# A change to a kernel

A Trainium2 kernel in Tile. Each change is traced through the code before it is run; then its result is given, and at the end why.

## The inputs

From the reference program:

~~~python
D_MODEL = 1024
BATCH = 1
SEQ = 512
DEPTH = 1
D_MIX = 2 * D_MODEL
SSD_INNER = D_MIX // 2
SSD_HEAD_DIM = 64
SSD_HEADS = SSD_INNER // SSD_HEAD_DIM
SSD_GROUPS = 2
SSD_HEADS_PER_GROUP = SSD_HEADS // SSD_GROUPS
SSD_STATE = 128
CONV_WIDTH = 4
CONV_DIM = SSD_INNER + 2 * SSD_GROUPS * SSD_STATE
CHUNK = 128
POOL_WINDOWS = (2, 4, 8, 16)
POOL_WIDTH = D_MIX - SSD_INNER
POOL_GROUP_DIM = POOL_WIDTH // len(POOL_WINDOWS)
IN_PROJ_DIM = SSD_INNER + CONV_DIM + SSD_HEADS + POOL_WIDTH
MEM_LEN = 256
XATTN_HEADS = 4
XATTN_HEAD_DIM = D_MODEL // XATTN_HEADS
D_FF = int(math.ceil((8 * D_MODEL / 3) / 256) * 256)
EPS = 1e-6
kernel_name = "hybrid_ssd_pool_xattn_block"
_drawn_inputs = setup_inputs
def setup_inputs(seed: int = 0) -> dict:
    key = jax.random.key(seed)
    ks = iter(jax.random.split(key, 32))
    f32 = jnp.float32
    def nrm(shape, fan_in):
        return jax.random.normal(next(ks), shape, f32) * (fan_in ** -0.5)
    def gain(shape):
        return 1.0 + 0.02 * jax.random.normal(next(ks), shape, f32)
    L = DEPTH
    x = jax.random.normal(next(ks), (BATCH, SEQ, D_MODEL), f32)
    mem = jax.random.normal(next(ks), (BATCH, MEM_LEN, D_MODEL), f32)
    dt0 = jnp.exp(jax.random.uniform(next(ks), (L, SSD_HEADS), f32, math.log(1e-3), math.log(1e-1)))
    dt_bias = dt0 + jnp.log(-jnp.expm1(-dt0))
    a_log = jnp.log(jax.random.uniform(next(ks), (L, SSD_HEADS), f32, 1.0, 16.0))
    return {
        "x": x,
        "mem": mem,
        "mix_norm": gain((L, D_MODEL)),
        "w_in": nrm((L, D_MODEL, IN_PROJ_DIM), D_MODEL),
        "conv_w": nrm((L, CONV_WIDTH, CONV_DIM), CONV_WIDTH),
        "conv_b": 0.02 * jax.random.normal(next(ks), (L, CONV_DIM), f32),
        "dt_bias": dt_bias,
        "a_log": a_log,
        "d_skip": gain((L, SSD_HEADS)),
        "ssd_norm": gain((L, SSD_INNER)),
        "pool_w": nrm((L, len(POOL_WINDOWS), POOL_GROUP_DIM, POOL_GROUP_DIM), POOL_GROUP_DIM),
        "pool_scale": gain((L, POOL_WIDTH)),
        "w_out_mix": nrm((L, D_MIX, D_MODEL), D_MIX),
        "xattn_norm": gain((L, D_MODEL)),
        "mem_norm": gain((L, D_MODEL)),
        "w_q": nrm((L, D_MODEL, D_MODEL), D_MODEL),
        "w_kv": nrm((L, D_MODEL, 2 * D_MODEL), D_MODEL),
        "w_o": nrm((L, D_MODEL, D_MODEL), D_MODEL),
        "ffn_norm": gain((L, D_MODEL)),
        "w_gate_up": nrm((L, D_MODEL, 2 * D_FF), D_MODEL),
        "w_down": nrm((L, D_FF, D_MODEL), D_FF),
        "final_norm": gain((D_MODEL,)),
    }
def setup_inputs(seed=0):
    import zlib
    import numpy as np
    out = dict(_drawn_inputs(seed))
    spreads = {}
    factors = {'mix_norm': 2.97,
     'conv_b': 3.505,
     'd_skip': 188.158,
     'ssd_norm': 5.442,
     'pool_scale': 5.763,
     'xattn_norm': 8.0,
     'mem_norm': 8.0,
     'ffn_norm': 5.067,
     'final_norm': 20.563}
    for name, (base, spread) in spreads.items():
        noise = np.random.default_rng([zlib.crc32(name.encode()), seed]).standard_normal(out[name].shape)
        drawn = base * np.exp(spread * noise) if base else spread * noise
        out[name] = __import__('jax').numpy.asarray(drawn.astype(out[name].dtype))
    for name, factor in factors.items():
        out[name] = (out[name] * factor).astype(out[name].dtype)
    return out
~~~

## The kernel

This version passes the check below. Parts that the changes do not touch are left out, as marked.

~~~python
from contextlib import ExitStack
import concourse.bass as bass
import concourse.tile as tile
from concourse import mybir
from concourse._compat import with_exitstack
F32 = mybir.dt.float32
F32R = mybir.dt.float32r
AF = mybir.ActivationFunctionType
ALU = mybir.AluOpType
AX = mybir.AxisListType
P = 128
S = 512
DM = 1024
KT = DM // P
NC = 4
# ... lines 16 to 24 left out
CHUNKS = [("g", b, ks, 512) for b in range(5) for ks in ((0, 1), (2, 3))] + [("g", 5, (0, 1, 2, 3), 256)]
# ... lines 26 to 30 left out
SPEC = [
# ... lines 32 to 46 left out
    "U:5.1", "U:5.2 Y:4.0", "U:5.5", "U:5.6 Y:4.1", "U:5.3", "U:5.7", "U:5.4 G",
# ... lines 48 to 50 left out
def hybrid_block(ctx: ExitStack, tc: tile.TileContext, a: dict, out: bass.AP,
# ... lines 52 to 54 left out
    wraw = ctx.enter_context(tc.tile_pool(name="wraw", bufs=wb[0]))
    whi_p = ctx.enter_context(tc.tile_pool(name="whi", bufs=wb[1]))
# ... lines 57 to 65 left out
    def T(base, dt=F32, n=512):
        return act.tile([P, n], dt, tag="a", name=nm("t_" + base))
    def PS(base):
        return psum.tile([P, 512], F32, tag="ps", name=nm(base))
# ... lines 70 to 73 left out
    def col(i, rows=None):
        return vec[:, i:i + 1] if rows is None else vec[rows, i:i + 1]
# ... lines 76 to 80 left out
    nc.vector.memset(ones, 1.0 / DM)
# ... lines 82 to 95 left out
        nc.tensor.matmul(ps, whi, xhi, start=start, stop=False)
        nc.tensor.matmul(ps, whi, xlo, start=False, stop=False)
        nc.tensor.matmul(ps, wlo, xhi, start=False, stop=stop)
    def proj(ps, w, xs, n=P):
# ... lines 100 to 104 left out
    def split_into(hi, lo, src, scale=None):
        if scale is None:
            nc.scalar.copy(hi, src)
            nc.vector.tensor_tensor(out=lo, in0=src, in1=hi.bitcast(F32), op=ALU.subtract)
        else:
            nc.scalar.activation(hi, src, AF.Identity, scale=scale)
            nc.vector.scalar_tensor_tensor(out=lo, in0=src, scalar=scale, in1=hi.bitcast(F32),
                                           op0=ALU.mult, op1=ALU.subtract)
    def split(base, src, scale=None, n=512):
        hi, lo = T(base + "h", F32R, n), T(base + "l", F32R, n)
        split_into(hi, lo, src, scale)
        return hi, lo
    units = {}
    ready = {}
    def add_unit(key, ap, n):
        units[key] = (ap, n)
    def load_strassen(key):
# ... lines 122 to 134 left out
        elif f == 2:
            sw[c, 2] = plain("12", "m2")
        elif f == 4:
            sw[c, 4] = plain("22")
        elif f == 7 or f == 5 and (c, 5) not in sw:
            sw[c, f] = plain("21")
            nc.gpsimd.dma_start(sw[c, f][:, :n], quad("11" if f == 7 else "22"), accum_op=ALU.add)
        ready[key] = None
    def load_unit(key):
# ... lines 144 to 148 left out
        ready[key] = raw
    def split_unit(key):
        n = units[key][1]
        raw = ready[key]
        if key[0] == "s":
            c, f = key[1:]
            if f == 6 and (c, 6) not in sw:
                sw[c, 6] = sw.pop((c, 1))
                nc.vector.tensor_tensor(out=sw[c, 6][:, :n], in0=sw[c, 6][:, :n], in1=sw[c, 5][:, :n], op=ALU.add)
                yield
            if f == 3:
                sw[c, 3] = sw.pop((c, 2))
                add = nc.vector.tensor_tensor(out=sw[c, 3][:, :n], in0=sw[c, 3][:, :n], in1=sw[c, 6][:, :n], op=ALU.add)
                if sw[c, "drained"] is not None:
                    after(add, sw[c, "drained"])
# ... lines 164 to 167 left out
        if key[0] == "s" and f == (6 if CHUNKS[c][0] == "d" else 5):
            sw[c, "drained"] = st["first rest"] if f == 6 else st.get("drained")
        nc.scalar.copy(hi[:, :n], raw[:, :n])
        yield
        nc.vector.tensor_tensor(out=lo[:, :n], in0=raw[:, :n], in1=hi.bitcast(F32)[:, :n], op=ALU.subtract)
        ready[key] = (hi, lo)
        if key[0] == "s" and f == 2 and CHUNKS[c][:2] != ("g", 5):
# ... lines 175 to 177 left out
            nc.gpsimd.dma_start(sw[c, 6][:, :n], sw[c, 5][:, :n], accum_op=ALU.add)
        yield
    def after(later, earlier):
        tc.add_manual_dep(later.ins, earlier.ins.name,
                          mybir.DependencyInfo(mybir.DependencyClass.NoSync, mybir.DependencyReason.DATA),
                          reason="order on one engine")
# ... lines 184 to 189 left out
    def splits(dsts, names, srcs, scale=None):
        out_ = []
        for (b, n), src in zip(names, srcs):
            hi = T(b + "h", F32R, n)
            if scale is None:
                nc.scalar.copy(hi, src)
            else:
                nc.scalar.activation(hi, src, AF.Identity, scale=scale)
            out_.append(hi)
        yield
        for key, (b, n), src, hi in zip(dsts, names, srcs, out_):
            lo = T(b + "l", F32R, n)
            if scale is None:
                nc.vector.tensor_tensor(out=lo, in0=src, in1=hi.bitcast(F32), op=ALU.subtract)
            else:
                nc.vector.scalar_tensor_tensor(out=lo, in0=src, scalar=scale, in1=hi.bitcast(F32),
                                               op0=ALU.mult, op1=ALU.subtract)
# ... lines 207 to 216 left out
    for c, (_, _, pairs, width) in enumerate(CHUNKS):
        for f in (1, 2, 3, 4, 5, 6, 7):
            add_unit(("s", c, f), None, len(pairs) * width)
    sw = {}
    st = {}
# ... lines 222 to 225 left out
    def slot(*items):
        slots.append([i for i in items if i is not None])
    count = {}
    class Rms:
        def __init__(self, base, acc, n=512, o=0, parts=True):
            self.base, self.acc, self.n, self.o, self.parts = base, acc, n, o, parts
        def split(self, full=KT):
            n = self.n
            assert count[self.acc] == full, "the sum of squares is not complete"
            self.src = src = st[self.acc][:, self.o:self.o + n]
            if self.parts:
                hi, lo = T(self.base + "h", F32R, n), T(self.base + "l", F32R, n)
                last = nc.scalar.copy(hi, src)
                self.src = [hi, lo]
            else:
                last = st[self.acc, "sq"]
            self.pre = nc.scalar.preload_act_table_set("natural_log_exp_and_others")
            after(self.pre, last)
            yield
            if self.parts:
                nc.vector.tensor_tensor(out=lo, in0=src, in1=hi.bitcast(F32), op=ALU.subtract)
# ... lines 247 to 254 left out
        def post(self):
            n, base, ps = self.n, self.base, self.ps
            y = T(base + "y", n=n)
            ln = nc.scalar.activation(y, ps[:, :n], AF.Ln, bias=eps)
            after(ln, self.pre)
            nc.scalar.activation(y, y, AF.Exp, scale=-0.5)
            yield
            t = T(base + "t", n=n)
            nc.vector.scalar_tensor_tensor(out=t, in0=ps[:, :n], scalar=eps, in1=y, op0=ALU.add, op1=ALU.mult)
            nc.vector.scalar_tensor_tensor(out=t, in0=t, scalar=-0.5, in1=y, op0=ALU.mult, op1=ALU.mult)
            nc.vector.scalar_tensor_tensor(out=t, in0=t, scalar=1.5, in1=y, op0=ALU.add, op1=ALU.mult)
            st[base,] = t
    def sq_acc(name, src, n=512):
        count[name] = count.get(name, 0) + 1
        if count[name] == 1:
            st[name] = T(name, n=n)
            nc.scalar.activation(st[name], src, AF.Square)
        else:
            sq = T("sq", n=n)
            st[name, "sq"] = nc.scalar.activation(sq, src, AF.Square)
            nc.vector.tensor_tensor(out=st[name], in0=st[name], in1=sq, op=ALU.add)
# ... lines 276 to 281 left out
        it.ps = PS(name)
        return it.ps
    rms1 = Rms("r1", "xacc", parts=False)
    def i_start(its):
        it = Item(keys=["dt"] + [k for i in its[1:] for k in i.keys])
        def prep():
            xt = {}
            for kind, i in [(t[0], int(t[1])) for t in start.split()]:
# ... lines 290 to 292 left out
                elif kind == "w":
                    load_unit(it.keys[i])
                elif kind in "hH":
                    ap, n = units[it.keys[i]]
                    if kind == "h":
                        ready[it.keys[i]] = wraw.tile([P, 1024], F32, tag="raw", name=nm("raw"))
                    c = slice(0, n // 2) if kind == "h" else slice(n // 2, n)
                    nc.sync.dma_start(ready[it.keys[i]][:, c], ap[:, c])
# ... lines 301 to 303 left out
            for kind, i in [(t[0], int(t[1])) for t in start.split()]:
                if kind == "x":
                    st["xg"][i] = split("xg", xt[i], col(V_MIX + i))
                elif kind == "w":
                    drain(split_unit(it.keys[i]))
                elif kind in "hH":
                    n = units[it.keys[i]][1]
                    if kind == "h":
                        raws[i] = ready[it.keys[i]]
                        ready[it.keys[i]] = (whi_p.tile([P, 1024], F32R, tag="hi", name=nm("whi")),
                                             wlo_p.tile([P, 1024], F32R, tag="lo", name=nm("wlo")))
                    c = slice(0, n // 2) if kind == "h" else slice(n // 2, n)
                    hi, lo = ready[it.keys[i]]
                    split_into(hi[:, c], lo[:, c], raws[i][:, c])
                elif kind == "q":
                    sq_acc("xacc", xt[i])
                elif kind == "r":
# ... lines 321 to 323 left out
        def mm():
# ... lines 325 to 329 left out
            for t in smm.split():
# ... lines 331 to 336 left out
                whi, wlo = ready[it.keys[u]]
                mm3(pss[u][0:n, :], whi[:, k * n:(k + 1) * n], wlo[:, k * n:(k + 1) * n],
                    st["xg"][k][0], st["xg"][k][1], k == 0, k == KT - 1)
        it.prep, it.mm = prep, mm
        return it
    def i_norm(*ks):
        def prep():
# ... lines 344 to 353 left out
            if KT - 1 in ks:
                st["decb"], dl = st["decay"]
                nc.scalar.activation(st["decb"], dl, AF.Exp)
        return Item(prep=prep)
    def i_dt():
        it = Item()
        def post():
# ... lines 361 to 363 left out
            R = slice(0, 96)
# ... lines 365 to 369 left out
            nc.vector.tensor_scalar(out=xr[R], in0=xr[R], scalar1=bias, scalar2=0.0, op0=ALU.add, op1=ALU.max)
            e = T("dte")
            nc.scalar.activation(e[R], ax[R], AF.Exp, scale=-1.0)
            na = SM("na", [P, 1])
            nc.scalar.activation(na[R], col(V_ALOG, R), AF.Exp)
            yield
            u = T("dtu")
            nc.vector.tensor_scalar(out=u[R], in0=e[R], scalar1=1.0, scalar2=None, op0=ALU.add)
# ... lines 378 to 380 left out
            nc.vector.scalar_tensor_tensor(out=e[R], in0=u[R], scalar=1.0, in1=e[R],
                                           op0=ALU.subtract, op1=ALU.subtract)
            nc.vector.tensor_tensor(out=l[R], in0=l[R], in1=e[R], op=ALU.subtract)
            dt = T("dt")
            nc.vector.tensor_tensor(out=dt[R], in0=l[R], in1=xr[R], op=ALU.add)
# ... lines 386 to 388 left out
            nc.vector.tensor_tensor_scan(acs[R], smask[R], adt[R], 0.0, ALU.mult, ALU.add)
            d_acs = dram.tile([H, S], F32, name="d_acs")
            d_last = dram.tile([H, NC], F32, name="d_last")
            last = SM("last", [P, NC])
            nc.vector.tensor_copy(last[R], acs[R].rearrange("p (c l) -> p c l", l=P)[:, :, P - 1])
            nc.sync.dma_start(d_acs, acs[32:48, :])
            nc.sync.dma_start(d_last, last[32:48, :])
# ... lines 396 to 404 left out
            for c in range(NC):
                cs = slice(c * P, (c + 1) * P)
                nc.scalar.activation(ex[64:96, cs], acs[64:96, cs], AF.Exp, scale=-1.0,
                                     bias=last[64:96, c:c + 1])
# ... lines 409 to 411 left out
        it.post = post
        return it
    def i_tok():
        it = Item()
# ... lines 416 to 424 left out
        it.mm, it.post = mm, post
        return it
    def i_xbc(i):
        m = XBC_ORDER[i]
        g = i // 6
        it = Item(keys=[("xbc", i)])
        def mm():
            proj(hold(it, "xbc"), ready[("xbc", i)], st["xg" if i < raw_n else "u"])
        def post():
# ... lines 434 to 436 left out
            nc.scalar.activation(y, xr, AF.Identity, scale=col(V_CW + 3 * 12 + m), bias=col(V_CB + m))
            yield
            for s in (1, 2, 3):
                nc.vector.scalar_tensor_tensor(out=y[:, s:], in0=xr[:, :S - s],
                                               scalar=col(V_CW + (3 - s) * 12 + m),
                                               in1=y[:, s:], op0=ALU.mult, op1=ALU.add)
# ... lines 443 to 446 left out
            elif i % 6 == 1:
# ... lines 448 to 451 left out
        it.mm, it.post = mm, post
        return it
    def i_btm(g):
        it = Item()
        def mm():
            pt = hold(it, "btm")
            for c in range(NC):
                cs = slice(c * P, (c + 1) * P)
                nc.tensor.transpose(pt[:, cs], st["Bf", g][:, cs], ident)
        def post():
            yield from splits([("Bt", g)], [("btm", 512)], [it.ps])
        it.mm, it.post = mm, post
        return it
    def i_cb(g):
        it = Item()
        def mm():
# ... lines 468 to 470 left out
            for c in range(NC):
                cs = slice(c * P, (c + 1) * P)
                mm3(ps[:, cs], bh[:, cs], bl[:, cs], ch[:, cs], cl[:, cs], True, True)
# ... lines 474 to 479 left out
        it.mm, it.post = mm, post
        return it
    def i_tokens(g, c):
        it = Item()
        cs = slice(c * P, (c + 1) * P)
        def mm():
            pt = hold(it, "xst")
            for i in range(4):
                nc.tensor.transpose(pt[:, i * P:(i + 1) * P], st["xs", 4 * g + i][:, cs], ident)
# ... lines 489 to 500 left out
        it.mm, it.post = mm, post
        return it
    def i_states(g, c):
        it = Item()
        cs = slice(c * P, (c + 1) * P)
        def mm():
            bh, bl = st["Bt", g]
            xh, xl = st["xd", g, c]
            mm3(hold(it, "st"), bh[:, cs], bl[:, cs], xh, xl, True, True)
        def post():
# ... lines 511 to 513 left out
            else:
# ... lines 515 to 517 left out
                nc.vector.tensor_tensor(out=f, in0=f, in1=it.ps, op=ALU.add)
# ... lines 519 to 521 left out
        it.mm, it.post = mm, post
        return it
    def load_abc(j):
        ts_ = []
        for q in range(2):
            t = T("abc")
            nc.sync.dma_start(t, st["d_acs"][2 * j + q:2 * j + q + 1, :].broadcast_to([P, S]))
            ts_.append(t)
# ... lines 530 to 533 left out
        st["abc", j] = ts_
        st["E", j] = E
    def i_pair(j, load=None):
        g, i = j // 4, j % 4
        it = Item()
        js = slice(i * P, (i + 1) * P)
        def prep():
            tok = st["tok"]
            if load is not None:
# ... lines 543 to 547 left out
            for q in range(2):
# ... lines 549 to 552 left out
                for c in range(NC):
                    cs = slice(c * P, (c + 1) * P)
                    if q in dact:
                        nc.scalar.activation(D[:, cs], abc[:, cs], AF.Relu, scale=-1.0,
                                             bias=tok[:, c, 32 + h:33 + h])
                    else:
                        nc.vector.tensor_scalar(out=D[:, cs], in0=abc[:, cs], scalar1=tok[:, c, 32 + h:33 + h],
                                                scalar2=0.0, op0=ALU.subtract, op1=ALU.min)
            yield
            nc.scalar.activation(E, E, AF.Exp)
            for q in range(2):
                nc.scalar.activation(Ds[q], Ds[q], AF.Exp, scale=-1.0 if q in dact else 1.0)
# ... lines 565 to 572 left out
            for q in range(2):
                nc.vector.tensor_tensor(out=ml[:, :, q, :], in0=Mv[q], in1=mh.bitcast(F32)[:, :, q, :],
                                        op=ALU.subtract)
                yield
            it.mh, it.ml, it.E = mh, ml, E
        def mm():
# ... lines 579 to 581 left out
            for c in range(1, NC):
                ph, pl = st["pr", g, c]
                cs = slice(c * P, (c + 1) * P)
                mm3(it.po[:, (c - 1) * P:c * P], ph[:, js], pl[:, js], ch[:, cs], cl[:, cs], True, True)
            it.pd = psum.tile([P, 1024], F32, tag="pd", name=nm("pd"), bufs=1)
            for c in range(NC):
                xh, xl = st["xc", g, c]
                mm3(it.pd[:, c * 256:(c + 1) * 256], xh[:, js], xl[:, js],
                    mh[:, c].rearrange("p q l -> p (q l)"), ml[:, c].rearrange("p q l -> p (q l)"), True, True)
        def post():
            y = T("y")
            xs = st["xs", j]
            for q in range(2):
                rows = slice(64 * q, 64 * q + 64)
                nc.vector.scalar_tensor_tensor(
                    out=y[rows].rearrange("p (c l) -> p c l", l=P),
                    in0=xs[rows].rearrange("p (c l) -> p c l", l=P),
                    scalar=col(V_DSK + j, rows),
                    in1=it.pd[rows].rearrange("p (c q l) -> p c q l", q=2, l=P)[:, :, q, :],
                    op0=ALU.mult, op1=ALU.add)
                yield
            nc.vector.tensor_tensor(out=it.E, in0=it.po[:, 0:384], in1=it.E, op=ALU.mult)
            nc.vector.tensor_tensor(out=y[:, P:], in0=y[:, P:], in1=it.E, op=ALU.add)
            st["y", j] = y
        it.prep, it.mm, it.post = prep, mm, post
        return it
    def i_z(j):
        it = Item(keys=[("z", j)])
        def mm():
            proj(hold(it, "z"), ready[("z", j)], st["u"])
# ... lines 612 to 615 left out
        it.mm, it.post = mm, post
# ... lines 617 to 629 left out
    def i_v(m):
        it = Item(keys=[("v", m)])
        def mm():
            proj(hold(it, "v"), ready[("v", m)], st["u"])
        def post():
# ... lines 635 to 637 left out
            if w == 2:
                nc.scalar.activation(v, it.ps, AF.Copy, scale=0.5)
                yield
                nc.vector.tensor_tensor(out=d[:, 1:], in0=v[:, :S - 1], in1=v[:, 1:], op=ALU.subtract)
                nc.vector.memset(d[:, 0:1], 0.0)
            else:
# ... lines 644 to 646 left out
                nc.vector.tensor_tensor_scan(sm[:, :w], v[:, :w], zeros[:, :w], 0.0, ALU.add, ALU.add)
                nc.vector.tensor_tensor_scan(sm[:, w:], v[:, w:], v[:, :S - w], sm[:, w - 1:w], ALU.add, ALU.subtract)
                nc.vector.tensor_tensor(out=d[:, :w - 1], in0=sm[:, :w - 1], in1=vec[:, V_RC:V_RC + w - 1],
                                        op=ALU.mult)
                nc.vector.tensor_tensor(out=d[:, :w - 1], in0=d[:, :w - 1], in1=v[:, :w - 1], op=ALU.subtract)
                nc.vector.scalar_tensor_tensor(out=d[:, w - 1:], in0=sm[:, w - 1:], scalar=1.0 / w,
                                               in1=v[:, w - 1:], op0=ALU.mult, op1=ALU.subtract)
            yield
            yield from splits([("pd", m)], [("pd", 512)], [d])
        it.mm, it.post = mm, post
        return it
    def i_pool(g):
        it = Item(keys=[("pw", g // 2)] if g % 2 == 0 else [])
        def mm():
            wh, wl = ready[("pw", g // 2)]
            it.ps = []
            for dt in range(2):
                ps = PS("po")
                it.ps.append(ps)
                for kt in range(2):
                    o = (g % 2) * 512 + kt * 256 + dt * P
                    xh, xl = st["pd", 2 * g + kt]
                    mm3(ps, wh[:, o:o + P], wl[:, o:o + P], xh, xl, kt == 0, kt == 1)
# ... lines 670 to 674 left out
        it.mm, it.post = mm, post
        return it
    def i_op(m):
        it = Item(keys=[("op", m)])
# ... lines 679 to 681 left out
        def mm():
            proj(hold(it, "op"), ready[("op", m)], [st["pg", k] for k in range(8)])
        def post():
            nc.vector.tensor_tensor(out=it.x, in0=it.x, in1=it.ps, op=ALU.add)
            st["hp", m] = it.x
        it.prep, it.mm, it.post = prep, mm, post
# ... lines 688 to 691 left out
    def i_os(m):
        it = Item(keys=[("os", m)])
        def mm():
            proj(hold(it, "os"), ready[("os", m)], [st["yg", k] for k in range(8)])
        def post():
            t = mul("ot", it.ps, st["ry",])
            h = st["hp", m]
            nc.vector.tensor_tensor(out=h, in0=h, in1=t, op=ALU.add)
# ... lines 700 to 704 left out
        it.mm, it.post = mm, post
# ... lines 706 to 718 left out
        it = Item()
# ... lines 720 to 731 left out
        it.mm, it.post = rmsm.mm, post
# ... lines 733 to 735 left out
    def mem_forms(i, even, odd):
        a_, b_ = slice(0, P), slice(P, MEM)
        w = T("vx")
        w5, w7, w6, w4 = [w[:, P * n:P * n + P] for n in range(4)]
        nc.vector.tensor_tensor(out=w5, in0=even[:, a_], in1=even[:, b_], op=ALU.subtract)
        nc.vector.tensor_tensor(out=w7, in0=odd[:, b_], in1=even[:, b_], op=ALU.subtract)
        nc.vector.scalar_tensor_tensor(out=w6, in0=w5, scalar=-1.0, in1=odd[:, b_], op0=ALU.mult, op1=ALU.subtract)
        nc.vector.scalar_tensor_tensor(out=w4, in0=w6, scalar=-1.0, in1=odd[:, a_], op0=ALU.mult, op1=ALU.subtract)
        yield
        hi, lo = split("vx", w)
        for n, f in enumerate((5, 7, 6, 4)):
            st["X", "mn", f, i] = hi[:, P * n:P * n + P], lo[:, P * n:P * n + P]
        for f, k, o in ((1, 0, a_), (2, 1, a_), (3, 1, b_)):
            st["X", "mn", f, i] = tuple(t[:, o] for t in st["mn"][2 * i + k])
    def i_k(h):
        it = Item(keys=[("k", 2 * h), ("k", 2 * h + 1)])
        def mm():
            it.ps = [PS("k") for _ in range(2)]
            for d in range(2):
                wh, wl = ready[("k", 2 * h + d)]
                for k in range(KT):
                    ws = slice(k * P, (k + 1) * P)
                    both = st["mn both"][k]
                    nc.tensor.matmul(it.ps[d], wh[:, ws], both, start=k == 0, stop=False, skip_group_check=True)
                    nc.tensor.matmul(it.ps[d][:, 0:MEM], wl[:, ws], both[:, 0:MEM], start=False, stop=k == KT - 1,
                                     skip_group_check=True)
        def post():
            t, u = T("kr"), T("kf")
            for d in range(2):
                ds_ = slice(d * MEM, (d + 1) * MEM)
                nc.scalar.copy(t[:, ds_], it.ps[d][:, MEM:])
                nc.vector.tensor_tensor(out=u[:, ds_], in0=it.ps[d][:, 0:MEM], in1=t[:, ds_], op=ALU.add)
            yield
            yield from splits([("kT", h)], [("kT", 512)], [u])
        it.mm, it.post = mm, post
        return it
    def i_v2(f):
        it, _, _ = product("v", 0, f, None)
        def post():
# ... lines 775 to 778 left out
            elif f in (2, 3):
                t = st["v", 1 if f == 2 else 6]
                nc.vector.tensor_tensor(out=t, in0=t, in1=ps, op=ALU.add)
                yield from splits([("V", int(f == 3), 0)], [("V", 512)], [t])
            elif f == 7:
                t = st["v", 5]
                nc.vector.scalar_tensor_tensor(out=t, in0=t, scalar=-1.0, in1=ps, op0=ALU.mult, op1=ALU.subtract)
                yield from splits([("V", 1, 1)], [("V", 512)], [t])
            else:
                t = T("vu")
                nc.scalar.activation(t, ps, AF.Copy, scale=-1.0)
                yield from splits([("V", 0, 1)], [("V", 512)], [t])
            yield
        it.post = post
        return it
    def i_q(m):
        it = Item(keys=[("q", m)])
        def mm():
            proj(hold(it, "q"), ready[("q", m)], [st["hg", k] for k in range(8)])
        def post():
            yield from splits([("q", m)], [("q", 512)], [it.ps])
        it.mm, it.post = mm, post
        return it
    def i_r2t():
        it = Item()
# ... lines 804 to 812 left out
        it.mm, it.post = mm, post
        return it
    def i_score(h):
        it = Item()
        def mm():
            kh, kl = st["kT", h]
            it.ps = []
            for b in range(2):
                ps = PS("sc")
                it.ps.append(ps)
                for c in (2 * b, 2 * b + 1):
                    cs = slice(c * P, (c + 1) * P)
                    for d in range(2):
                        qh, ql = st["q", 2 * h + d]
                        ds_ = slice(d * MEM, (d + 1) * MEM)
                        mm3(ps[:, (c % 2) * MEM:(c % 2) * MEM + MEM], qh[:, cs], ql[:, cs],
                            kh[:, ds_], kl[:, ds_], d == 0, d == 1)
        def post():
# ... lines 831 to 833 left out
            for b in range(2):
                pv = it.ps[b].rearrange("p (c m) -> p c m", m=MEM)
                mx = SM("mx", [P, 2])
                nc.vector.tensor_reduce(out=mx, in_=pv, axis=AX.X, op=ALU.max)
                nb = SM("nb", [P, 2])
                nc.vector.scalar_tensor_tensor(out=nb, in0=mx, scalar=-1.0, in1=sc[:, 2 * b:2 * b + 2],
                                               op0=ALU.mult, op1=ALU.mult)
                ssum = SM("ssum", [P, 2])
                p = T("p")
                for ci in range(2):
                    nc.scalar.activation(p[:, ci * MEM:(ci + 1) * MEM], pv[:, ci, :], AF.Exp,
                                         scale=sc[:, 2 * b + ci:2 * b + ci + 1], bias=nb[:, ci:ci + 1],
                                         accum_out=ssum[:, ci:ci + 1])
                yield
                rs = SM("rs", [P, 2])
                nc.vector.reciprocal(rs, ssum)
                for ci in range(2):
                    nc.vector.tensor_scalar(out=p[:, ci * MEM:(ci + 1) * MEM], in0=p[:, ci * MEM:(ci + 1) * MEM],
                                            scalar1=rs[:, ci:ci + 1], scalar2=None, op0=ALU.mult)
                st["p", h].append(p)
        it.mm, it.post = mm, post
        return it
    def i_ptr(h):
        it = Item()
        def mm():
            it.ps = [PS("pT") for _ in range(2)]
            for mt in range(2):
                for c in range(NC):
                    o = (c % 2) * MEM + mt * P
                    nc.tensor.transpose(it.ps[mt][:, c * P:(c + 1) * P], st["p", h][c // 2][:, o:o + P], ident)
        def post():
            yield from splits([("P", h, mt) for mt in range(2)], [("P", 512)] * 2, it.ps)
        it.mm, it.post = mm, post
        return it
    def i_pv(h):
        it = Item()
        def mm():
            it.ps = []
            for d in range(2):
                ps = PS("o")
                it.ps.append(ps)
                o = (h % 2) * 256 + d * P
                for mt in range(2):
                    vh, vl = st["V", mt, h // 2]
                    xh, xl = st["P", h, mt]
                    mm3(ps, vh[:, o:o + P], vl[:, o:o + P], xh, xl, mt == 0, mt == 1)
        def post():
            yield from splits([("o", 2 * h + d) for d in range(2)], [("o", 512)] * 2, it.ps)
        it.mm, it.post = mm, post
        return it
    def i_o(m):
        it = Item(keys=[("o", m)])
        def mm():
            proj(hold(it, "wo"), ready[("o", m)], [st["o", k] for k in range(8)])
        def post():
            h = st["h1", m]
            nc.vector.tensor_tensor(out=h, in0=h, in1=it.ps, op=ALU.add)
            yield
            i, c = m // 2, m % 2
            if c == 0:
                st["F", i] = T("fa"), T("fb")
            for k in range(2):
                nc.scalar.activation(st["F", i][k][:, 256 * c:256 * c + 256], h[:, 256 * k:256 * k + 256],
                                     AF.Identity, scale=col(V_FFN + m))
            yield
            if c == 1:
                yield from forms("fg", i, *st["F", i])
        it.mm, it.post = mm, post
        return it
    BANK = {1: "A", 6: "A", 7: "A", 4: "A", 5: "B", 3: "B", 2: "C"}
    def product(stage, block, f, part):
        x = {"g": "fg", "d": "ff", "v": "mn"}[stage]
        tts = 1 if stage == "v" else 2
        chunks = [c for c, ch in enumerate(CHUNKS) if ch[0] == stage and ch[1] == block]
        pairs = [(c, i, n) for c in chunks for n, i in enumerate(CHUNKS[c][2])]
        width = CHUNKS[chunks[0]][3]
        begins, ends = part in (None, 0), part in (None, 1, 3)
        if part is not None:
            one = chunks[min(part, 1)]
            pairs = [p for p in pairs if p[0] == one]
            if part >= 2:
# ... lines 915 to 920 stand in the diff
                if bank == ("v", "A"):
                    st["vAB"] = psum.tile([P, 1024], F32, tag="pd", name=nm("vAB"), bufs=1)
                    st[bank] = [st["vAB"][:, 0:512]]
                elif bank == ("v", "B"):
                    st[bank] = [st["vAB"][:, 512:1024]]
                else:
                    st[bank] = [PS(stage + BANK[f]) for _ in range(tts)]
# ... lines 928 to 942 stand in the diff
        it, ends, width = product("g", b, f, part)
        def add(base, tt, k):
            g = st[base, tt][:, :width]
            st["drained"] = nc.vector.tensor_tensor(out=g, in0=g, in1=it.ps[tt], op=ALU.add)
            return g
        def gate(g, c):
            st["silu"] = nc.scalar.activation(g, g, AF.Silu, scale=st["r3",][:, c:c + 1])
        def post():
            if f in (1, 6, 5):
                for tt in range(2):
                    t = st["up"[f == 5] + str(f), tt] = T("gu")
                    nc.scalar.copy(t[:, :width], it.ps[tt])
            elif f in (2, 3):
                base, k = ("u1", 0) if f == 2 else ("u6", 1)
                gs = [add(base, tt, k) for tt in range(2)]
                yield
                yield from need("r3")
                for tt in range(2):
                    gate(gs[tt], 2 * k + tt)
                    st["gate", k, tt] = st[base, tt]
            elif f == 7:
                us = [add("p5", tt, 1) for tt in range(2)]
                yield
                for tt in range(2):
                    nc.vector.scalar_tensor_tensor(out=us[tt], in0=us[tt], scalar=st["nr3",][:, 2 + tt:3 + tt],
                                                   in1=st["gate", 1, tt][:, :width], op0=ALU.mult, op1=ALU.mult)
                    st["fft", b, 1, tt] = st["p5", tt]
            else:
                for tt in range(2):
                    g = st["gate", 0, tt][:, :width]
                    st["drained"] = nc.vector.scalar_tensor_tensor(
                        out=g, in0=it.ps[tt], scalar=st["nr3",][:, tt:tt + 1], in1=g, op0=ALU.mult, op1=ALU.mult)
                    st["fft", b, 0, tt] = st["gate", 0, tt]
            yield
        it.post = post if ends else None
        return it
    def i_turnff(b, i):
        it = Item()
        def mm():
            it.ps = psum.tile([P, 1024], F32, tag="pd", name=nm("ffT"), bufs=1)
            for k in (1, 0):
                for c in range(2):
                    for tt in range(2):
                        o = 512 * k + 256 * c + P * tt
                        nc.tensor.transpose(it.ps[:, o:o + P], st["fft", b, k, tt][:, (2 * i + c) * P:(2 * i + c + 1) * P],
                                            ident)
        def post():
            F = T("fa"), T("fb")
            for k in (1, 0):
                nc.scalar.copy(F[k], it.ps[:, 512 * k:512 * k + 512])
            yield
            yield from forms("ff", 2 * b + i, *F)
        it.mm, it.post = mm, post
        return it
    def forms(x, i, FA, FB):
        lo_, hi_ = slice(0, 256), slice(256, 512)
        def cast(base, src, w=None):
            h = T(base, F32R)
            nc.scalar.copy(h if w is None else h[:, w], src)
            return h
        def rest(dst, src, h):
            nc.vector.tensor_tensor(out=dst, in0=src, in1=h.bitcast(F32), op=ALU.subtract)
        H1 = cast("xh", FA)
        H4 = cast("xq", FB[:, hi_], lo_)
        M = T("x57")
        nc.vector.tensor_tensor(out=M[:, lo_], in0=FA[:, lo_], in1=FB[:, lo_], op=ALU.subtract)
        nc.vector.tensor_tensor(out=M[:, hi_], in0=FB[:, hi_], in1=FB[:, lo_], op=ALU.subtract)
        yield
        L1 = T("xl", F32R)
        st["first rest"] = nc.vector.tensor_tensor(out=L1, in0=FA, in1=H1.bitcast(F32), op=ALU.subtract)
        st["X", x, 1, i], st["X", x, 2, i] = (H1[:, lo_], L1[:, lo_]), (H1[:, hi_], L1[:, hi_])
        H2 = cast("xh", M)
        N = T("x64")
        nc.vector.scalar_tensor_tensor(out=N[:, lo_], in0=M[:, lo_], scalar=-1.0, in1=FB[:, hi_],
                                       op0=ALU.mult, op1=ALU.subtract)
        nc.vector.scalar_tensor_tensor(out=N[:, hi_], in0=N[:, lo_], scalar=-1.0, in1=FA[:, hi_],
                                       op0=ALU.mult, op1=ALU.subtract)
        yield
        H3 = cast("xh", N)
        L2 = T("xl", F32R)
        rest(L2, M, H2)
        st["X", x, 5, i], st["X", x, 7, i] = (H2[:, lo_], L2[:, lo_]), (H2[:, hi_], L2[:, hi_])
        yield
        rest(H4[:, hi_], FB[:, hi_], H4[:, lo_])
        st["X", x, 3, i] = H4[:, lo_], H4[:, hi_]
        L3 = T("xl", F32R)
        rest(L3, N, H3)
        st["X", x, 6, i], st["X", x, 4, i] = (H3[:, lo_], L3[:, lo_]), (H3[:, hi_], L3[:, hi_])
    def i_turn(r, c):
        it = Item()
        def mm():
            pt = hold(it, "hT")
            for i in range(4):
                nc.tensor.transpose(pt[:, i * P:(i + 1) * P], st["h1", 4 * r + i][:, c * P:(c + 1) * P], ident)
        def post():
            st["h", c, r] = T("hT")
            nc.scalar.copy(st["h", c, r], it.ps)
            if (r, c) == (0, 0):
                st["s3"] = small.tile([P, 32], F32, tag="s3", name="s3", bufs=1)
            nc.scalar.activation(T("sq"), st["h", c, r], AF.Square, accum_out=st["s3"][:, 4 * r + c:4 * r + c + 1])
            if (r, c) == (1, 3):
                yield
                v, y, w, p, n = [st["s3"][:, o:o + 4] for o in (8, 12, 16, 20, 24)]
                nc.vector.tensor_tensor(out=v, in0=st["s3"][:, 0:4], in1=st["s3"][:, 4:8], op=ALU.add)
                nc.vector.tensor_scalar(out=v, in0=v, scalar1=1.0 / DM, scalar2=EPS, op0=ALU.mult, op1=ALU.add)
                nc.scalar.activation(y, v, AF.Ln)
                nc.scalar.activation(y, y, AF.Exp, scale=-0.5)
                nc.vector.tensor_tensor(out=w, in0=v, in1=y, op=ALU.mult)
                nc.vector.tensor_tensor(out=w, in0=w, in1=y, op=ALU.mult)
                nc.vector.tensor_scalar(out=w, in0=w, scalar1=-0.5, scalar2=1.5, op0=ALU.mult, op1=ALU.add)
                nc.vector.tensor_tensor(out=p, in0=w, in1=y, op=ALU.mult)
                st["drained"] = nc.vector.tensor_scalar(out=n, in0=p, scalar1=-1.0, scalar2=None, op0=ALU.mult)
                st["nr3",], st["r3",] = n, p
        it.mm, it.post = mm, post
        return it
    INTO = {1: (0, 0, 1), 2: (0, 0, 1), 6: (0, 1, 1), 5: (1, 1, -1), 7: (1, 1, -1), 3: (0, 1, 1), 4: (1, 0, -1)}
    def i_down(p, f, part=None):
        it, ends, _ = product("d", p, f, part)
        def post():
            r, k, sign = INTO[f]
            last = p == 2
            if last and f == 2:
# ... lines 1065 to 1090 stand in the diff
        nc.vector.tensor_tensor(out=h, in0=h, in1=st["G"][0], op=ALU.mult)
    def i_gain():
        def prep():
            st["G"] = []
# ... lines 1095 to 1126 stand in the diff
    dt = i_dt()
    slot(i_start([dt, x0, x1]), Item(post=dt.post), Item(post=x0.post), Item(post=x1.post))
    def num(t):
        return [int(c) for c in t.split(".")]
    makers = {
        "x": i_xbc, "z": i_z, "v": i_v, "p": i_pool, "op": i_op, "os": i_os, "bt": i_btm, "cb": i_cb,
        "tk": i_tok, "n": i_norm, "ab": lambda j: Item(prep=lambda: load_abc(j)), "t": i_tokens, "s": i_states,
        "P": lambda j: i_pair(j, j + 1 if j < 7 else None), "g": i_gate,
        "ys": lambda: Item(prep=rmsy.split), "yr": lambda: rm(rmsy), "ml": i_memld, "mm": i_mem, "k": i_k,
        "r2": lambda: rm(rms2), "rt": i_r2t, "q": i_q, "S": i_score, "T": i_ptr, "V": i_v2, "vf": i_memforms, "O": i_pv,
        "o": i_o, "U": i_gu, "Y": i_turnff, "H": i_turn, "d": i_down, "G": i_gain,
    }
    for line in (spec or SPEC):
        its = []
        for tok_ in line.split():
            name, _, arg = tok_.partition(":")
            its.append(makers[name](*(num(arg) if arg else [])))
        slot(*its)
    plan = []
    need_ = []
    for sl in slots:
        for it in sl:
            plan.extend(it.keys)
        need_.append(len(plan))
    lead = len(slots[0][0].keys)
    plan = plan[lead:]
    lpos = spos = 0
    def advance(t):
        nonlocal lpos, spos
        want = need_[min(t, len(slots) - 1)] - lead
        while spos < want:
            while lpos < min(spos + (7 if plan[spos][0] == "s" else wb[0] - 1), len(plan)):
                load_unit(plan[lpos])
                lpos += 1
            yield from split_unit(plan[spos])
            spos += 1
    def begin(sl, phase):
        gens = []
        for it in sl:
            fn = getattr(it, phase)
            if fn is not None:
                gens.append((fn.__qualname__.split(".")[-3] + "." + phase, fn))
        return gens
    def run(fns):
        live = []
        for name, fn in fns:
            live.append((name, fn, None))
        first = True
        rounds = 0
        while live:
            rounds += 1
            assert rounds < 500, "an item waits for a value that no other item makes"
            nxt = []
            for name, fn, g in live:
                done = False
                if first:
                    g = fn()
                    if g is None:
                        done = True
                if not done:
                    try:
                        next(g)
                    except StopIteration:
                        done = True
                if dbg is not None:
                    dbg(nc, name, (), st)
                if not done:
                    nxt.append((name, fn, g))
            first = False
            live = nxt
    engs = {"p": mybir.EngineType.PE, "a": mybir.EngineType.Activation, "d": mybir.EngineType.DVE, "s": mybir.EngineType.SP}
    with tc.manual_schedule(engines={engs[e] for e in eng}) if eng else ExitStack():
        head = ExitStack()
        head.enter_context(tc.manual_schedule(engines={engs[e] for e in "ads" if e not in eng}))
        run(begin(slots[0], "prep"))
        for t in range(len(slots) + 1):
            if t == hu:
                head.close()
            work = []
            if t > 0:
# ... lines 1207 to 1213 left out
            if t < len(slots):
                for name, fn in begin(slots[t], "mm"):
                    fn()
                    if dbg is not None:
# ... lines 1218 to 1220 left out
def _pack(inp):
# ... lines 1222 to 1249 left out
    for c, (stage, b, pairs, n) in enumerate(CHUNKS):
        for q, (r, k) in enumerate(((0, 0), (0, 1), (1, 0), (1, 1))):
            for j, i in enumerate(pairs):
                src = {"d": lambda: wd[i, k, :, r], "v": lambda: wv2[i, k, :, r],
                       "g": lambda: wg[i, k, :, r, 512 * b:512 * b + n]}[stage]
# ... lines 1255 to 1280 left out
def kernel(**inputs):
# ... lines 1282 to 1288 left out
    out = nc.dram_tensor("out", (S, DM), F32, kind="ExternalOutput").ap()
# ... lines 1290 to 1293 left out
~~~

## The check

Each version is built for the chip and then run in the instruction-level simulator with its race detector on. The run must end, and the outputs must be finite and agree with the reference within bounds. A version can fail by a data race, a semaphore race, a deadlock, NaN or inf, wrong values, a read of memory that it has not written, or a refusal by the build. The simulator fills memory that was never written with NaN and refuses most reads of bytes that still belong to an earlier tile. Tile gives a tile its slot at its first write; tiles of one tag take their slots in the order in which the code first writes them, while other ready work may be reordered; a deadlock over slots is found when the kernel is built.

## Change 1, to the kernel above

~~~diff
--- before.py
+++ after.py
@@ -915,6 +915,7 @@
                 pairs = pairs[part - 2:part - 1]
             chunks = [one] if part < 3 else []
         it = Item(keys=[("s", c, f) for c in chunks])
+        cut = stage == "d" and block == 2 and f == 4
         def mm():
             bank = (stage, BANK[f])
             if f in (1, 2, 5) and begins:
@@ -928,15 +929,16 @@
             it.ps = [t[:, :width] for t in st[bank]]
             for tt in range(tts):
                 ts_ = slice(tt * P, (tt + 1) * P)
-                first = f in (1, 2, 5) and begins
-                for c, i, n in pairs:
-                    wh, wl = ready[("s", c, f)]
-                    ws = slice(width * n, width * n + width)
-                    xh, xl = st["X", x, f, i]
-                    for p, w in ((xh, wh), (xl, wh), (xh, wl)):
-                        nc.tensor.matmul(it.ps[tt], p[:, ts_], w[:, ws], start=first,
-                                         stop=(c, i, n) == pairs[-1] and p is xh and w is wl, skip_group_check=True)
-                        first = False
+                for o, e in ((0, width // 2), (width // 2, width)) if cut and tt else ((0, width),):
+                    first = f in (1, 2, 5) and begins
+                    for c, i, n in pairs:
+                        wh, wl = ready[("s", c, f)]
+                        ws = slice(width * n + o, width * n + e)
+                        xh, xl = st["X", x, f, i]
+                        for p, w in ((xh, wh), (xl, wh), (xh, wl)):
+                            nc.tensor.matmul(it.ps[tt][:, o:e], p[:, ts_], w[:, ws], start=first,
+                                             stop=(c, i, n) == pairs[-1] and p is xh and w is wl, skip_group_check=True)
+                            first = False
         it.mm = mm
         return it, ends, width
     def i_gu(b, f, part=None):
@@ -1065,26 +1067,50 @@
                 st["pre"] = nc.scalar.preload_act_table_set("natural_log_exp_and_others")
                 after(st["pre"], st["silu"])
             for tt in range(2):
-                h = st["h", 2 * k + tt, r]
-                st["drained"] = nc.vector.tensor_tensor(out=h, in0=h, in1=it.ps[tt],
-                                                        op=ALU.add if sign > 0 else ALU.subtract)
-                if last and f in (2, 3, 7, 4):
-                    squares(2 * k + tt, r)
-                if last and f == 2:
-                    gain(tt)
-                if last and f == 4:
-                    final([tt])
+                c = 2 * k + tt
+                h = st["h", c, r]
+                for half in (slice(0, 256), slice(256, 512)) if last and f == 4 and tt else (slice(0, 512),):
+                    d = nc.vector.tensor_tensor(out=h[:, half], in0=h[:, half], in1=it.ps[tt][:, half],
+                                                op=ALU.add if sign > 0 else ALU.subtract)
+                    st["drained"] = d
+                    if last and f in (7, 4):
+                        queue("DVE", d)
+                    if last and f in (2, 3, 7, 4):
+                        squares(c, r, half)
+                    if last and f == 4 and tt and half.start == 0:
+                        scale(3, 1)
+                        chain(0)
+                if last and f in (2, 3):
+                    gain(c)
+                if last and f == 7:
+                    chain(c)
+                    scale(c, 0)
             if last and f == 7:
-                gain(2)
-                gain(3)
-                final([2, 3])
+                scale(2, 1)
+            if last and f == 4:
+                st["half"]()
+                chain(1)
+                scale(0, 0)
+                scale(1)
             yield
         it.post = post if ends else None
         return it
-    def squares(c, r):
-        if (c, r) == (0, 0):
+    tail = {}
+    def queue(engine, ins):
+        if engine in tail:
+            after(ins, tail[engine])
+        tail[engine] = ins
+    def squares(c, r, half):
+        if "s4" not in st:
             st["s4"] = small.tile([P, 32], F32, tag="s4", name="s4", bufs=1)
-        nc.scalar.activation(T("sq"), st["h", c, r], AF.Square, accum_out=st["s4"][:, 4 * r + c:4 * r + c + 1])
+        o = 20 if (c, r, half.start) == (1, 1, 0) else 4 * r + c
+        sq = nc.scalar.activation(T("sq")[:, half], st["h", c, r][:, half], AF.Square, accum_out=st["s4"][:, o:o + 1])
+        if r:
+            queue("ACT", sq)
+        if o == 20:
+            q = st["s4"][:, 1:2]
+            st["half"] = lambda: queue("DVE", nc.vector.scalar_tensor_tensor(
+                out=q, in0=st["s4"][:, o:o + 1], scalar=1.0 / DM, in1=q, op0=ALU.mult, op1=ALU.add))
     def gain(c):
         h, q = st["h", c, 0], st["s4"][:, c:c + 1]
         nc.vector.tensor_scalar(out=q, in0=q, scalar1=1.0 / DM, scalar2=EPS, op0=ALU.mult, op1=ALU.add)
@@ -1095,32 +1121,42 @@
             for r in range(2):
                 t = T("gain")
                 nc.sync.dma_start(t, a["fin"][:, 512 * r:512 * r + 512].broadcast_to([P, 512]))
+                nc.scalar.activation(t, t, AF.Copy, scale=-0.5)
                 st["G"].append(t)
         return Item(prep=prep)
-    def final(cs):
-        v, y, w, p = [st["s4"][:, o + cs[0]:o + cs[-1] + 1] for o in (4, 8, 12, 16)]
-        nc.vector.scalar_tensor_tensor(out=v, in0=v, scalar=1.0 / DM, in1=st["s4"][:, cs[0]:cs[-1] + 1],
-                                       op0=ALU.mult, op1=ALU.add)
+    def chain(c):
+        q, v, y, w, p = [st["s4"][:, o + c:o + c + 1] for o in (0, 4, 8, 12, 16)]
+        if c == 1:
+            queue("DVE", nc.vector.scalar_tensor_tensor(out=v, in0=v, scalar=1.0 / DM, in1=q, op0=ALU.mult, op1=ALU.add))
+        else:
+            nc.gpsimd.tensor_scalar(out=v, in0=v, scalar1=1.0 / DM, scalar2=q, op0=ALU.mult, op1=ALU.add)
         ln = nc.scalar.activation(y, v, AF.Ln)
         after(ln, st["pre"])
-        nc.scalar.activation(y, y, AF.Exp, scale=-0.5)
-        if len(cs) == 1:
-            nc.vector.scalar_tensor_tensor(out=w, in0=v, scalar=y, in1=y, op0=ALU.mult, op1=ALU.mult)
+        queue("ACT", ln)
+        queue("ACT", nc.scalar.activation(y, y, AF.Exp, scale=-0.5))
+        if c == 1:
+            scale(0, 1)
+            queue("DVE", nc.vector.scalar_tensor_tensor(out=w, in0=v, scalar=y, in1=y, op0=ALU.mult, op1=ALU.mult))
+            queue("DVE", nc.vector.scalar_tensor_tensor(out=p, in0=w, scalar=3.0, in1=y, op0=ALU.subtract, op1=ALU.mult))
         else:
-            nc.vector.tensor_tensor(out=w, in0=v, in1=y, op=ALU.mult)
-            nc.vector.tensor_tensor(out=w, in0=w, in1=y, op=ALU.mult)
-        nc.vector.tensor_scalar(out=w, in0=w, scalar1=-0.5, scalar2=1.5, op0=ALU.mult, op1=ALU.add)
-        nc.vector.tensor_tensor(out=p, in0=w, in1=y, op=ALU.mult)
-        for c in cs:
-            rows = slice(c * P, (c + 1) * P)
-            r_ = st["s4"][:, 16 + c:17 + c]
-            for r in range(2):
-                o = st["h", c, r]
-                if r == 0:
-                    nc.scalar.activation(o, o, AF.Copy, scale=r_)
-                else:
-                    nc.vector.scalar_tensor_tensor(out=o, in0=o, scalar=r_, in1=st["G"][1], op0=ALU.mult, op1=ALU.mult)
-                nc.sync.dma_start(out[rows, 512 * r:512 * r + 512], o)
+            nc.gpsimd.tensor_tensor(out=w, in0=v, in1=y, op=ALU.mult)
+            nc.gpsimd.tensor_tensor(out=w, in0=w, in1=y, op=ALU.mult)
+            nc.gpsimd.tensor_scalar(out=p, in0=w, scalar1=3.0, scalar2=y, op0=ALU.subtract, op1=ALU.mult)
+    def scale(c, *rs):
+        rows = slice(c * P, (c + 1) * P)
+        r_ = st["s4"][:, 16 + c:17 + c]
+        for r in rs or (0, 1):
+            o = st["h", c, r]
+            if r == 1:
+                queue("DVE", nc.vector.scalar_tensor_tensor(out=o, in0=o, scalar=r_, in1=st["G"][1],
+                                                            op0=ALU.mult, op1=ALU.mult))
+                nc.sync.dma_start(out[rows, 512:], o)
+            elif c < 2:
+                queue("ACT", nc.scalar.activation(o, o, AF.Copy, scale=r_))
+                (nc.scalar if c == 1 else nc.sync).dma_start(out[rows, 0:512], o)
+            else:
+                nc.gpsimd.tensor_scalar(out=o, in0=o, scalar1=r_, scalar2=None, op0=ALU.mult)
+                nc.sync.dma_start(out[rows, 0:512], o)
     def rm(r):
         return Item(mm=r.mm, post=r.post)
     x0, x1 = i_xbc(0), i_xbc(1)
~~~

### Trace

1. The hunks in order.
- `product`: adds `cut` (stage d, block 2, f 4) and splits the token-tile-1 matmuls into columns 0:256 and 256:512 of one PSUM bank.
- `i_down.post`: adds per half. It calls `gain` at f 2 and 3, `chain`/`scale` at f 7, and interleaves them at f 4.
- New `tail`/`queue`: same-engine order edges.
- `squares`: takes a half, uses column 20 of `s4`, and defines `st["half"]`.
- `i_gain`: scales both `G` tiles (tag "a") by -0.5 on ScalarE.
- `final` becomes `chain` and `scale`, with work on GpSimd and one output DMA from the scalar queue.

2. Split matmuls. For tt=0, `cut and tt` is 0, so the only pair is (0, width), the old loop. For tt=1 the pairs are (0,256) and (256,512), with `ws = slice(width * n + o, width * n + e)`. For n=1 that is 512:768, then 768:1024. Both halves cover the same contraction terms. Could the second half clear the first half's bits? `first = f in (1, 2, 5) and begins` is False for f=4, so no start flag is set. Bank A was opened at f=1 and all 512 columns carry a set bit. By the Trainium skill's PSUM page, a matmul without `first_mm` accumulates where the bit is set, and `last_mm` has no effect, so two stops are harmless. The split is sound.

3. Does VectorE read half 0 of the bank while TensorE writes half 1? The skill's PSUM page makes that a collision even on disjoint columns. All matmuls are traced in `mm`, before `post`, and Tile serialises same-bank pairs of two engines within a tensor. The read of `it.ps[tt][:, half]` therefore also waits for the later half's matmuls. That costs overlap but leaves no race.

4. Shapes in `post`. Unsplit items use `slice(0, 512)`. The old add took `h` (512 wide) with `it.ps[tt]`, so the d width is 512. For f=4, INTO gives r=1, k=0: tt=0 gives c=0 whole, and tt=1 gives c=1 in two halves. Together the halves cover h[1,1] once, with subtraction as before.

5. Does `gain` at f=3 come too early? It multiplies h[c,0] in place. Contributions to r=0 are f 1, 2 for k=0 and f 6, 3 for k=1. The order of the d items is left out, but the old code ran `gain(2)` at f=7 on completed values, so 3 precedes 7. If f=6 came after f=3, its add would land after the sum of squares even in the passing code, so 6 precedes 3. At f=3, c is 2 then 3, and each `squares(c, r, half)` reads h before `gain(c)` writes it. Tile keeps that order.

6. Columns of `s4` (32 wide): q 0..3, v 4..7, y 8..11, w 12..15, p 16..19, and new 20. `squares(1,1,0:256)` writes column 20. `squares(1,1,256:512)` has start 256, so it writes 4+1=5. (1,1) is squared only at f=4, always in two halves. `T("sq")[:, half]` leaves columns unwritten, but no code reads those tiles. `if "s4" not in st` first fires at f=2, c=0.

7. Is `o` in the lambda the right one? It is local to the call that defines it, value 20; the second call has its own frame. `st["half"]()` runs after both halves and gives q1 = s4[20]/1024 + q1. The q1 on the right was written by `gain(1)` at f=2 and includes EPS. `chain(1)` then forms v = s4[5]/1024 + q1, the full mean square. For c=0, 2, 3, `scalar1=1.0 / DM, scalar2=q` gives the same form, and each v column is written by `squares` before its chain.

8. Arithmetic. The old factor was y(1.5 - 0.5 v y²). The new p = (w - 3)y is -2 times that. `nc.scalar.activation(t, t, AF.Copy, scale=-0.5)` makes both G tiles -0.5 times the gain. r=0 takes G[0] in `gain` and then p; r=1 takes p and `G[1]`. Each product has one -2 and one -0.5, so the factor is restored exactly once on both halves.

9. Outputs. At f=7: (2,0), (3,0), (2,1). At f=4: (3,1), then inside `chain(1)` (0,1), then (0,0), and `scale(1)` with empty `rs` gives (1,0) and (1,1). That is eight distinct blocks, each once. p3 was made at f=7 before (3,1). `chain(0)` makes p0 before (0,1) and (0,0). p1 is made before `scale(1)`.

10. Do the order edges form a cycle? `queue` always points from an earlier-traced instruction to a later one. The f=4 VectorE order is d0, d1 half 0, scale(3,1), d1 half 1, half, v1, scale(0,1), w1, p1, scale(1,1). The ScalarE order is square 0, square 1 half 0, ln0, exp0, square 1 half 1, ln1, exp1, scale(0,0), scale(1,0). ln0 needs GpSimd's v0, which needs square 0. scale(3,1) needs exp3, earlier still. scale(0,1) needs p0, hence exp0. Every need points backwards, so these edges close no cycle. DVE and ACT edges each join one engine's instructions.

11. GpSimd operands. `v, q, y, w, p` and h are SBUF tiles, none PSUM, which the skill's PSUM page would forbid. The ops are `tensor_tensor` and `tensor_scalar`, all fp32, with scalars of [P,1]. Two mix an immediate first scalar with a pointer second. The Trainium skill does not say that GpSimd refuses this mix, so it remains a small build risk. Chained instructions work on the same partitions, so each core reads what it wrote itself, and Tile adds any waits needed.

12. ScalarE now waits for the G DMA in `i_gain.prep`. Could it sit in front of work that must free G's slot? If ScalarE is in manual order, the copy blocks later ScalarE work until the DMA has a tag "a" slot. Later tag "a" tiles already queue behind G's first write, so only non-allocating ScalarE work, such as a weight `nc.scalar.copy(hi[:, :n], ...)` feeding the last reader of an old tile, could close a cycle. The pool size and the `eng` default are in left-out lines. This remains possible and unproven.

13. Activation tables. `pre` comes before the last stage's squares, and `ln` stays after `pre`. Copy and Square are cheap filler functions, and the skill's ScalarE page says such functions are in every set. G's Copy before `pre` needs no extra set. The scalar-queue DMA reads h[1,0] after its ScalarE write, and Tile supplies that wait.

14. Weighing. No wrong value, unwritten read or unordered access was found. The residual risks are the slot wait of step 12 and the mixed scalars of step 11. The riskiest new access is the read of `it.ps[1][:, 0:256]` beside writes to the other half of its bank, closed by all matmuls being traced before `post` and Tile's same-bank ordering. The forecast is that the version passes.

Verdict before the run: it passes the check (chance of passing: 82 in 100).

### Result

The version passed the check.

## Why change 1 passed

A near version read memory that it had not written, or went out of bounds:

~~~text
RuntimeError: Attempt to read data for sbuf tensor s4_7205 (id: 1302) accessed memory that's uninitialized
~~~

From that version to this one:

~~~diff
--- before.py
+++ after.py
@@ -1078,9 +1078,9 @@
                     if last and f in (2, 3, 7, 4):
                         squares(c, r, half)
-                if last and f in (2, 3):
-                    gain(c)
                     if last and f == 4 and tt and half.start == 0:
                         scale(3, 1)
                         chain(0)
+                if last and f in (2, 3):
+                    gain(c)
                 if last and f == 7:
                     chain(c)
~~~

The easiest place to break is `chain(0)`, the only writer of the factor for token tile 0, column 16 of `s4`. It must run before `scale(0, 1)` inside `chain(1)`.

In this version `if last and f == 4 and tt and half.start == 0:` sits in the half loop, so at f=4, tt=1, first half, `scale(3, 1)` and `chain(0)` both run. `nc.gpsimd.tensor_scalar(out=p, in0=w, ...)` then writes column 16 before any scaling reads it.

In the near version the same `if` stands under `if last and f in (2, 3):`. It asks for f=4 inside a branch that admits only 2 or 3, so it can never be true. `chain(0)` is never traced. `chain(1)` still calls `scale(0, 1)`, which reads `st["s4"][:, 16 + c:17 + c]` with c=0. That fits the message about uninitialized `s4`. The column is likely 16, as the message names only the tensor. The output block for tile 3, r=1 would also be missing there; no run shows that.

The rule comes from the message and the stated check: SBUF bytes must be written before they are read. The two accumulators of the split square are also covered: columns 20 and 5 are both written before `st["half"]()` and `chain(1)`.

On a chip. No chip run of this version is shown, and a pass in the simulator leaves that open.

The trace in hindsight. The forecast was right. Step 9 decided it: `chain(0)` makes p0 before (0,1) and (0,0), and the eight blocks recount to eight. Steps 6 and 7 close the other `s4` columns.

Step 13 goes beyond its source in "Copy and Square are cheap filler functions": the ScalarE page names relu, copy, identity and abs as being in every set, and does not name Square, so the claim about Square is unsupported.

The pass settles the doubts of step 11 (mixed scalars on GpSimd) and step 12 (slot wait on G) for the build and simulator. Step 12 rested on left-out lines. Steps 5 and 6 inferred the order of the d items. Step 8 rests on printed lines: the last line of `gain` multiplies h by `st["G"][0]`.

To carry over. When a batched computation is split into per-column calls placed under different branches, evaluate each call's full nested condition, and confirm that every column's writer is reached before the first call that reads it.
